# A change to a kernel

A Trainium2 kernel in Tile for eight cores. Each change is traced through the code before it is run; then its result is given, and at the end why.

## The inputs

From the reference program:

~~~python
D_MODEL = 1024
BATCH = 1
SEQ = 2048
DEPTH = 1
CHUNK = 64
Q_BLOCK = 128
EPS = 1e-6
SB_HEADS = 8
SB_HEAD_DIM = 64
SB_WIDTH = SB_HEADS * SB_HEAD_DIM
MLA_HEADS = 8
MLA_NOPE_DIM = 64
MLA_ROPE_DIM = 32
MLA_V_DIM = 64
MLA_Q_LORA = 384
MLA_KV_LORA = 256
MLA_QK_DIM = MLA_NOPE_DIM + MLA_ROPE_DIM
MLA_WIDTH = MLA_HEADS * MLA_V_DIM
ROPE_THETA = 10000.0
N_BRANCH = 2
IN_SPLIT_SIZES = (SB_WIDTH, SB_WIDTH, SB_WIDTH, SB_WIDTH,
                  MLA_Q_LORA, MLA_KV_LORA, MLA_ROPE_DIM, MLA_WIDTH,
                  N_BRANCH * D_MODEL)
IN_COLS = sum(IN_SPLIT_SIZES)
kernel_name = "hybrid_stickbreaking_mla_gated_block"
_drawn_inputs = setup_float32
def setup_float32(seed: int = 0) -> dict:
    key = jax.random.key(0)
    ks = jax.random.split(key, 16)
    f32 = jnp.float32
    def nrm(k, shape, fan_in):
        return jax.random.normal(k, shape, f32) * (fan_in ** -0.5)
    def gain(k, n):
        return 1.0 + 0.01 * jax.random.normal(k, (DEPTH, n), f32)
    return {
        "x": jax.random.normal(ks[0], (BATCH, SEQ, D_MODEL), f32),
        "norm_in_g": gain(ks[1], D_MODEL),
        "w_in": nrm(ks[2], (DEPTH, D_MODEL, IN_COLS), D_MODEL),
        "b_gate": 0.1 * jax.random.normal(ks[3], (DEPTH, N_BRANCH * D_MODEL), f32),
        "q_norm_g": gain(ks[4], MLA_Q_LORA),
        "w_q_up": nrm(ks[5], (DEPTH, MLA_Q_LORA, MLA_HEADS * MLA_QK_DIM), MLA_Q_LORA),
        "kv_norm_g": gain(ks[6], MLA_KV_LORA),
        "w_kv_up": nrm(ks[7], (DEPTH, MLA_KV_LORA, MLA_HEADS * (MLA_NOPE_DIM + MLA_V_DIM)), MLA_KV_LORA),
        "w_o_sb": nrm(ks[8], (DEPTH, SB_WIDTH, D_MODEL), SB_WIDTH),
        "w_o_mla": nrm(ks[9], (DEPTH, MLA_WIDTH, D_MODEL), MLA_WIDTH),
        "w_out": nrm(ks[10], (DEPTH, D_MODEL, D_MODEL), D_MODEL),
        "norm_f_g": 1.0 + 0.01 * jax.random.normal(ks[11], (D_MODEL,), f32),
    }
def setup_float32(seed=0):
    import zlib
    import numpy as np
    out = dict(_drawn_inputs(seed))
    spreads = {}
    factors = {'norm_in_g': 8.0, 'b_gate': 7.292, 'q_norm_g': 8.0, 'kv_norm_g': 8.0, 'norm_f_g': 5.653}
    for name, (base, spread) in spreads.items():
        noise = np.random.default_rng([zlib.crc32(name.encode()), seed]).standard_normal(out[name].shape)
        drawn = base * np.exp(spread * noise) if base else spread * noise
        out[name] = __import__('jax').numpy.asarray(drawn.astype(out[name].dtype))
    for name, factor in factors.items():
        out[name] = (out[name] * factor).astype(out[name].dtype)
    return out
def setup_inputs():
    return {k: jnp.asarray(v).astype(jnp.bfloat16) for k, v in setup_float32(0).items()}
~~~

## The kernel

This version passes the check below.

~~~python
import numpy as np
import ml_dtypes
import concourse.bass as bass
from concourse import mybir
F32 = mybir.dt.float32
BF = mybir.dt.bfloat16
HF = mybir.dt.float16
ALU = mybir.AluOpType
AF = mybir.ActivationFunctionType
AX = mybir.AxisListType
GROUPS = [list(range(8))]
EPS = 1e-6
NEG = -1.0e30
def input_shard_spec():
    return {}
def _rope_table():
    half = 16
    inv = (10000.0 ** (-np.arange(half, dtype=np.float32) / half)).astype(np.float32)
    out = np.zeros((8, 128, 2, 256), np.float32)
    for r in range(8):
        pos = np.concatenate([Q * 512 + r * 64 + np.arange(64) for Q in range(4)]).astype(np.float32)
        ang = inv[:, None] * pos[None, :]
        c, s = np.cos(ang), np.sin(ang)
        for hh in range(4):
            b = hh * 32
            out[r, b:b + 16, 0] = c
            out[r, b + 16:b + 32, 0] = c
            out[r, b:b + 16, 1] = -s
            out[r, b + 16:b + 32, 1] = s
    return out
def _consts():
    c = np.zeros((128, 1344), np.float32)
    c[:, 0:128] = np.eye(128)
    a = np.arange(128)[:, None]
    b = np.arange(128)[None, :]
    c[:, 128:256] = NEG
    key = a // 64 * 64 + (a - 1) % 64
    c[:, 256:384] = np.where(key < b, 0.0, NEG)
    c[0:64, 384:448] = NEG
    c[64:128, 448:512] = NEG
    c[:, 512:640] = np.where(key >= b, 1.0, 0.0)
    c[:, 640:768] = 1.0
    c[:, 960:1088] = np.eye(128, k=1) - np.eye(128)
    c[127, 1088] = 1.0
    c[127, 1216:1344] = 1.0
    c[:, 768:896] = NEG
    c[64:128, 896:960] = NEG
    return c.astype(ml_dtypes.bfloat16)
def kernel(tc, ins, outs):
    nc = tc.nc
    out = outs[0]
    x = ins["x"]
    w_in = ins["w_in"]
    pid = nc.sync.partition_id()
    ET = mybir.EngineType
    class Door:
        def __init__(self, outs_, sems, stream=None):
            self.outs, self.n, self.stream, self.cc = outs_, sems, stream, None
        def send(self, o, i, gather=False):
            if self.cc is None:
                with tc.collective(replica_groups=GROUPS, shared_outs=self.outs, sems=self.n, stream=self.stream) as self.cc:
                    self.sems = list(self.cc.sems)
                    self.go(o, i, gather)
            else:
                self.go(o, i, gather)
        def go(self, o, i, gather):
            s = self.sems.pop(0)
            if gather:
                n = self.cc.remote_dma_broadcast_einops(o, i, remote_sem=s, repeat="R p f -> S p R f")
            else:
                n = self.cc.remote_dma_broadcast_einops(o, i, remote_sem=s, rearrange="R p S f -> S p R f")
            self.cc.wait_inc(s, n, acquire=[o])
    def a2a(*pairs):
        door = Door([o for o, _ in pairs], len(pairs))
        for o, i in pairs:
            door.send(o, i)
    def after(ins_, dep):
        tc.add_manual_dep(ins_.ins, dep.ins.name, mybir.DependencyInfo(mybir.DependencyClass.Sync, mybir.DependencyReason.DATA), reason="queue order of the loads")
    P = tc.sbuf_pool(name="pers", bufs=1)
    man = tc.manual_schedule(engines={ET.PE, ET.Activation, ET.DVE, ET.SP, ET.Pool})
    with P as P, man:
        guard = [tc.psum_pool(name="ps", bufs=1)]
        ps = guard[0].__enter__()
        bank = [ps]
        def zt(name="z", dtype=F32):
            k = len(bank)
            return bank[-1].tile([128, 512 * (4 // mybir.dt.size(dtype))], dtype, name=name, tag="zkb"[k - 1], bufs=(6, 8, 6)[k - 1])
        def banks(name):
            guard.pop().__exit__(None, None, None)
            guard.append(tc.psum_pool(name=name, bufs=1, reuse_waits="tile"))
            bank.append(guard[0].__enter__())
        def split(z, a):
            return z[:].rearrange("p (a b) -> p a b", a=a)
        cst = P.tile([128, 1344], BF, name="cst")
        ident = cst[:, 0:128]
        tri1 = cst[:, 256:384]
        tri2 = cst[:, 128:384]
        mask_m1 = cst[:, 384:448]
        mask_m2 = cst[:, 448:512]
        upto = cst[:, 512:640]
        allk = cst[:, 640:768]
        shd = cst[:, 960:1088]
        sh0 = cst[:, 1088:1216]
        last = cst[:, 1216:1344]
        identh = P.tile([128, 128], HF, name="identh")
        nhalf = P.tile([128, 1], F32, name="nhalf")
        x_sb = P.tile([128, 2, 1024], BF, name="x_sb")
        xT = P.tile([128, 8, 256], HF, name="xT")
        vecT = P.tile([128, 32], F32, name="vecT")
        nQK = P.tile([128, 2048], HF, name="nQK")
        nKQ = P.tile([128, 2048], HF, name="nKQ")
        vN = P.tile([128, 16, 64], HF, name="vN")
        dV = P.tile([128, 16, 64], HF, name="dV")
        nM = P.tile([97, 2, 2048], HF, name="nM")
        vaug = P.tile([128, 16, 65], HF, name="vaug")
        gsig = P.tile([128, 16, 256], HF, name="gsig")
        silug = P.tile([128, 8, 256], HF, name="silug")
        wgr = P.tile([128, 8, 8, 2, 64], BF, name="wgr", tag="wgr", bufs=1)
        wgl = [P.tile([128, 8, 1024], BF, name="wgl0", tag="wgl0", bufs=1)]
        cd = nc.inline_tensor(_consts(), name="cst_tab")
        rd = nc.inline_tensor(_rope_table(), name="rope_tab")
        win_v = w_in[0].rearrange("(k p) c -> p k c", p=128)
        nc.vector.memset(nhalf[:], -0.5)
        nc.gpsimd.memset(nM[96:97, 1, :], 1.0)
        nc.gpsimd.memset(vaug[:, :, 64:65], 2.0)
        L = {3: P.tile([128, 16, 512], HF, name="L3", tag="L3", bufs=1)}
        def qcols(tile, lo, hi, Q, c0):
            return tile[lo:hi, Q * 512 + c0:(Q + 1) * 512]
        soft_list = [(Q, pr) for Q in (3, 2, 1, 0) for pr in range(2 * Q + 1, -1, -1)]
        def softs(n):
            tiles = []
            for Q, pr in soft_list[:n]:
                for i, (kk, qq, lo) in enumerate(((nKQ, nQK, 0), (nQK, nKQ, 64))):
                    kt = 2 * pr + i
                    c0 = max(0, kt - 4 * Q) * 128
                    z = zt("zs")
                    nc.tensor.matmul(z[:, c0:512], kk[lo:lo + 64, kt * 128:(kt + 1) * 128], qcols(qq, lo, lo + 64, Q, c0), start=True, stop=kt < 4 * Q)
                    tiles.append((Q, kt, c0, z))
            for Q, kt, c0, z in tiles:
                if kt >= 4 * Q:
                    nc.tensor.matmul(z[:, c0:c0 + 128], ident, tri1, start=False, stop=True)
            for Q, kt, c0, z in tiles:
                nc.scalar.activation(L[Q][:, kt, c0:512], z[:, c0:512], AF.Softplus)
            del soft_list[:n]
        carry = {}
        def gate(i):
            def unit(e):
                z = zt("zg")
                fused = len(bank) == 3
                b = 8 + (0, 2, 1, 3, 0, 0)[i] * 4 + e
                bias = vecT[:, b:b + 1]
                for k in range(8):
                    lw = wgr[:, k, (i - 4) * 4 + e, :, :] if i >= 4 else wgl[i // 2][:, k, ((i % 2) * 4 + e) * 128:((i % 2) * 4 + e + 1) * 128]
                    nc.tensor.matmul(z[:, 0:256], lw, xT[:, k, :], start=(k == 0), stop=(k == 7))
                if i >= 4:
                    nc.vector.tensor_copy(silug[:, (i - 4) * 4 + e, :], z[:, 0:256])
                elif fused:
                    nc.scalar.activation(gsig[:, i * 4 + e, :], z[:, 0:256], AF.Tanh, bias=bias, scale=0.5)
                else:
                    nc.vector.tensor_scalar(gsig[:, i * 4 + e, :], z[:, 0:256], 0.5, bias, ALU.mult, ALU.add)
            return [lambda e=e: unit(e) for e in range(4)]
        def sums(Q, kt):
            Lq, nk = L[Q], 4 * Q + 4
            if kt == nk - 1:
                carry[Q, kt] = None
            elif kt == nk - 2:
                carry[Q, kt] = (Lq[:, nk - 1, 256:512], 256)
            else:
                s = P.tile([128, 512], HF, name="s", tag="s", bufs=14)
                eng = nc.gpsimd if len(bank) == 3 and Q == 2 else nc.vector
                if kt == nk - 3:
                    eng.memset(s[:, 0:256], 0.0)
                    eng.tensor_tensor(s[:, 256:512], Lq[:, nk - 1, 256:512], Lq[:, nk - 2, 256:512], ALU.add)
                else:
                    eng.tensor_tensor(s[:], carry[Q, kt + 1][0], Lq[:, kt + 1, :], ALU.add)
                carry[Q, kt] = (s[:], 0)
        order = [(Q, kt) for Q in (2, 0, 1) for kt in range(4 * Q + 3, -1, -1)]
        done = [0]
        def soft_ready(Q, kt):
            return all((Q, pr) not in soft_list for pr in range((kt + 1) // 2, 2 * Q + 2))
        def more(n, lim):
            for _ in range(n):
                if done[0] < min(lim, len(order)) and soft_ready(*order[done[0]]):
                    sums(*order[done[0]])
                    done[0] += 1
        def mix(u, v):
            keyed = [((i + 0.5) / len(l), j, f) for j, l in enumerate((u, v)) for i, f in enumerate(l)]
            return [f for _, _, f in sorted(keyed, key=lambda t: t[:2])]
        def pace(units, slots):
            for _ in range(-(-len(units) // slots)):
                if units:
                    units.pop(0)()
        with tc.sbuf_pool(name="ph1", bufs=1) as S:
            wqk = S.tile([128, 8, 1024], BF, name="wqk", tag="wqk", bufs=1)
            wv = S.tile([128, 8, 512], BF, name="wv", tag="wv", bufs=1)
            wc = S.tile([128, 8, 672], BF, name="wc", tag="wc", bufs=1)
            wqu = S.tile([128, 3, 768], BF, name="wqu")
            wkvu = S.tile([128, 2, 1024], BF, name="wkvu")
            rope = S.tile([128, 2, 256], F32, name="rope")
            vec = S.tile([8, 128], BF, name="vec")
            vec2 = S.tile([32, 128], BF, name="vec2")
            st = S.tile([128, 8], F32, name="st")
            wz = S.tile([128, 512], BF, name="wz")
            nc.vector.memset(wz[:], 0.0)
            zw = zt("zw")
            def warm(n, cols=512):
                for _ in range(n):
                    nc.tensor.matmul(zw[:, 0:cols], wz[:, 0:128], wz[:, 0:cols], start=True, stop=True)
            warm(10)
            xv = x[0].rearrange("(t h s) d -> h s t d", t=2, h=2)
            for t in range(2):
                nc.sync.dma_start(out=x_sb[:, t, :], in_=xv[:, bass.ds(pid * 64, 64), t, :])
            nc.scalar.dma_start(out=cst[:], in_=cd[:, :])
            nc.scalar.activation(st[:, 7:8], nhalf[:], AF.Abs_reciprocal_sqrt)
            nc.sync.dma_start(out=vec[0:8, :], in_=ins["norm_in_g"][0].rearrange("(a b) -> a b", b=128))
            for i in range(4):
                nc.sync.dma_start(out=wqk[:, :, i * 256:(i + 1) * 256], in_=win_v[:, :, i * 256:(i + 1) * 256])
            nc.sync.dma_start(out=vec2[0:16, :], in_=ins["b_gate"][0].rearrange("(a b) -> a b", b=128))
            nc.sync.dma_start(out=vec2[16:19, :], in_=ins["q_norm_g"][0].rearrange("(a b) -> a b", b=128))
            nc.sync.dma_start(out=vec2[19:21, :], in_=ins["kv_norm_g"][0].rearrange("(a b) -> a b", b=128))
            nc.sync.dma_start(out=wc[:], in_=win_v[:, :, 2048:2720])
            nc.sync.dma_start(out=wqu[:], in_=ins["w_q_up"][0].rearrange("(k p) c -> p k c", p=128))
            nc.sync.dma_start(out=wkvu[:], in_=ins["w_kv_up"][0].rearrange("(k p) c -> p k c", p=128))
            nc.sync.dma_start(out=wv[:], in_=win_v[:, :, 1024:1536])
            nc.sync.dma_start(out=rope[:], in_=rd[bass.ds(pid, 1), :, :, :].rearrange("o p a b -> (o p) a b"))
            sqj = S.tile([128, 2, 1024], BF, name="sqj", tag="sM", bufs=1)
            nc.vector.tensor_copy(identh[:], ident)
            vp = zt("vp", BF)
            nc.tensor.transpose(vp[:, 0:8], vec[0:8, :], cst[0:8, 0:8])
            dg = S.tile([128, 2, 128], HF, name="dg")
            hps = []
            def squares(t):
                nc.scalar.activation(sqj[:, t, 0:512], x_sb[:, t, 0:512], AF.Square, accum_out=st[:, t:t + 1])
                nc.vector.scalar_tensor_tensor(sqj[:, t, 512:1024], x_sb[:, t, 512:1024], 1.0, x_sb[:, t, 512:1024], ALU.mult, ALU.mult, accum_out=st[:, 2 + t:3 + t])
                nc.vector.tensor_scalar(st[:, 2 + t:3 + t], st[:, 2 + t:3 + t], 1.0 / 1024, EPS, ALU.mult, ALU.add)
            def scales(t):
                nc.scalar.activation(st[:, 4 + t:5 + t], st[:, t:t + 1], AF.Abs_reciprocal_sqrt, scale=1.0 / 1024, bias=st[:, 2 + t:3 + t])
            def diagonal(t):
                nc.vector.tensor_scalar(dg[:, t, :], identh[:], st[:, 4 + t:5 + t], None, ALU.mult)
            def turned(t):
                hp = [zt("hp") for _ in range(2)]
                hps.append(hp)
                for k in range(8):
                    o = mid[:, t * 128:t * 128 + 128] if k == 4 else hp[k // 4][:, k % 4 * 128:k % 4 * 128 + 128]
                    nc.tensor.matmul(o, x_sb[:, t, k * 128:(k + 1) * 128], dg[:, t, :], start=True, stop=True)
                for k in range(5, 8):
                    nc.scalar.activation(xT[:, k, t * 128:(t + 1) * 128], hp[1][:, (k - 4) * 128:(k - 3) * 128], AF.Copy, scale=vecT[:, k:k + 1])
            def gains(t, k):
                nc.vector.tensor_tensor(xT[:, k:k + 2, t * 128:(t + 1) * 128], split(hps[t][0], 4)[:, k:k + 2], vecT[:, k:k + 2].unsqueeze(2).to_broadcast([128, 2, 128]), ALU.mult)
            mid = zt("mid")
            squares(0)
            scales(0)
            squares(1)
            diagonal(0)
            warm(3, 256)
            scales(1)
            nc.vector.tensor_copy(vecT[:, 0:8], vp[:, 0:8])
            turned(0)
            gains(0, 0)
            diagonal(1)
            warm(3, 256)
            turned(1)
            warm(2, 256)
            gains(0, 2)
            gains(1, 0)
            gains(1, 2)
            nc.vector.tensor_scalar(xT[:, 4, :], mid[:, 0:256], vecT[:, 4:5], None, ALU.mult)
            def pair(name="z"):
                return [zt(name) for _ in range(2)]
            def quarter(z, e):
                return z[e // 2][:, e % 2 * 256:e % 2 * 256 + 256]
            def heads(z, dst, cols, scale=1.0):
                dv = dst[:, :, cols].rearrange("p (a e) f -> p a e f", e=2)
                for e in range(2):
                    for a in range(2):
                        o, v = dv[:, a * 2:a * 2 + 2, e, :], split(z[a], 2)[e * 64:e * 64 + 64]
                        got = nc.vector.tensor_scalar_mul(o, v, scale) if a else nc.scalar.mul(o, v, scale)
                return got
            sQK = S.tile([128, 8, 256], HF, name="sQK")
            for i in range(2):
                z = pair()
                for e in range(4):
                    c0 = (i * 4 + e) * 128
                    for k in range(8):
                        nc.tensor.matmul(quarter(z, e), wqk[:, k, c0:c0 + 128], xT[:, k, :], start=(k == 0), stop=(k == 7))
                qk_done = heads(z, sQK[i * 64:(i + 1) * 64], slice(0, 256), 0.125 if i == 0 else 1.0)
            rQK = S.tile([128, 8, 256], HF, name="rQK")
            rKQ = S.tile([128, 8, 256], HF, name="rKQ")
            a2a((rQK[:], sQK[:]), (rKQ[0:64], sQK[64:128]), (rKQ[64:128], sQK[0:64]))
            wg = S.tile([128, 8, 1024], BF, name="wg", tag="wqk", bufs=1)
            for i in range(2):
                d = nc.sync.dma_start(out=wgl[0][:, :, i * 512:(i + 1) * 512], in_=win_v[:, :, 3232 + i * 1024:3744 + i * 1024])
                after(d, qk_done)
            for i in range(2):
                d = nc.sync.dma_start(out=wg[:, :, i * 512:(i + 1) * 512], in_=win_v[:, :, (1536, 2720)[i]:(2048, 3232)[i]])
                after(d, qk_done)
            vp = zt("vp2", BF)
            nc.tensor.transpose(vp[:, 0:21], vec2[0:21, :], cst[0:21, 0:21])
            nc.vector.tensor_copy(vecT[:, 8:29], vp[:, 0:21])
            nc.vector.tensor_scalar_mul(vecT[:, 8:24], vecT[:, 8:24], 0.5)
            gsc = S.tile([128, 5], F32, name="gsc")
            nc.vector.tensor_scalar_mul(gsc[:, 0:3], vecT[:, 24:27], float(np.sqrt(384.0 / 96.0)))
            nc.vector.tensor_scalar_mul(gsc[:, 3:5], vecT[:, 27:29], 16.0)
            ones = S.tile([128, 128], BF, name="ones")
            nc.vector.memset(ones[:], 1.0)
            wkr = S.tile([128, 8, 64], BF, name="wkr")
            nc.vector.tensor_copy(wkr[:, :, 0:32], wc[:, :, 640:672])
            nc.vector.tensor_copy(wkr[:, :, 32:48], wc[:, :, 656:672])
            nc.vector.tensor_copy(wkr[:, :, 48:64], wc[:, :, 640:656])
            wqr = S.tile([128, 3, 2, 8, 32], BF, name="wqr")
            wqu_v = wqu[:].rearrange("p k (h e) -> p k h e", e=96)
            wqn = S.tile([128, 3, 8, 64], BF, name="wqn")
            wkn = S.tile([128, 2, 8, 64], BF, name="wkn")
            wkv_v = wkvu[:].rearrange("p k (h e) -> p k h e", e=128)
            for j in range(3):
                nc.vector.tensor_copy(wqn[:, j], wqu_v[:, j, :, 0:64])
            for j in range(2):
                nc.vector.tensor_copy(wkn[:, j], wkv_v[:, j, :, 0:64])
            for j in range(3):
                nc.vector.tensor_copy(wqr[:, j, 0, :, :], wqu_v[:, j, :, 64:96])
                nc.vector.tensor_copy(wqr[:, j, 1, :, 0:16], wqu_v[:, j, :, 80:96])
                nc.vector.tensor_copy(wqr[:, j, 1, :, 16:32], wqu_v[:, j, :, 64:80])
            for _ in range(3):
                nc.vector.memset(zt("skip")[:, 0:1], 0.0)
            latA, latB = pair("latA"), pair("latB")
            dsts = [quarter(latA, 0), quarter(latA, 1), quarter(latA, 2), quarter(latB, 0), quarter(latB, 1), quarter(latA, 3)[0:64]]
            sq = S.tile([128, 5, 256], BF, name="sq")
            for j in (0, 1, 2, 5, 3, 4):
                for k in range(8):
                    lw = wkr[:, k, :] if j == 5 else wc[:, k, j * 128:(j + 1) * 128]
                    nc.tensor.matmul(dsts[j], lw, xT[:, k, :], start=(k == 0), stop=(k == 7))
                if j == 1:
                    nc.scalar.activation(sq[:, 0:2, :], split(latA[0], 2), AF.Square)
                if j == 5:
                    nc.scalar.activation(sq[:, 2, :], dsts[2], AF.Square)
            nc.scalar.activation(sq[:, 3:5, :], split(latB[0], 2), AF.Square)
            sM = S.tile([96, 8, 512], HF, name="sM", tag="sM", bufs=1)
            kt1 = S.tile([32, 256], F32, name="kt1")
            kt2 = S.tile([32, 256], F32, name="kt2")
            nc.vector.tensor_tensor(kt1[:], dsts[5][0:32], rope[0:32, 0, :], ALU.mult)
            nc.vector.tensor_tensor(kt2[:], dsts[5][32:64], rope[32:64, 1, :], ALU.mult)
            nc.vector.tensor_tensor(kt1[:], kt1[:], kt2[:], ALU.add)
            for eng, o, i, hi in ((nc.gpsimd, nKQ, rKQ, 0), (nc.vector, nQK, rQK, 0), (nc.gpsimd, nQK, rQK, 1), (nc.vector, nKQ, rKQ, 1)):
                ov = o[hi * 64:hi * 64 + 64].rearrange("p (q r f) -> p q r f", q=4, r=8)
                iv = i[hi * 64:hi * 64 + 64].rearrange("p r (q f) -> p q r f", q=4)
                if eng is nc.vector:
                    eng.tensor_copy(ov, iv)
                else:
                    eng.tensor_copy(ov[:, :, :, 1:64], iv[:, :, :, 0:63])
                    eng.tensor_copy(ov[:, :, :, 0:1], iv[:, :, :, 63:64])
            sV = [S.tile([128, 8, 2, 2, 64], HF, name=f"sV{b}") for b in range(2)]
            def vrows(z, b, t):
                nc.scalar.copy(sV[b][:, :, t, 0, :], z.rearrange("p (a b) -> p a b", a=8))
            def vdup(b):
                nc.gpsimd.tensor_copy(sV[b][0:64, :, :, 1, :], sV[b][64:128, :, :, 0, :])
                nc.gpsimd.tensor_copy(sV[b][64:128, :, :, 1, :], sV[b][0:64, :, :, 0, :])
            def values(b):
                return rVV[:, b], sV[b][:].rearrange("p s t v f -> p s (t v f)")
            zv = [ps.tile([128, 512], F32, name=f"zv{t}", tag=("pvs", "pvm")[t], bufs=1) for t in range(2)]
            for t in range(2):
                for k in range(8):
                    nc.tensor.matmul(zv[t][:], xT[:, k, t * 128:(t + 1) * 128], wv[:, k, :], start=(k == 0), stop=(k == 7))
                if t == 0:
                    for b, js in ((0, (0, 1, 2)), (1, (3, 4))):
                        for i, j in enumerate(js):
                            nc.tensor.matmul(quarter(latB, 2 + b), ones[:], sq[:, j, :], start=(i == 0), stop=(i == len(js) - 1))
            cn = S.tile([128, 5, 256], HF, name="cn")
            inv = S.tile([128, 2, 256], F32, name="inv")
            nc.vector.tensor_scalar(inv[:, 0, :], quarter(latB, 2), 384.0 * EPS, None, ALU.add)
            nc.vector.tensor_scalar(inv[:, 1, :], quarter(latB, 3), 256.0 * EPS, None, ALU.add)
            nc.scalar.activation(inv[:], inv[:], AF.Abs_reciprocal_sqrt)
            for j in (3, 4, 0, 1, 2):
                nc.vector.scalar_tensor_tensor(cn[:, j, :], dsts[j], gsc[:, j:j + 1], inv[:, 0 if j < 3 else 1, :], ALU.mult, ALU.mult)
            for t in range(2):
                vrows(zv[t][:], 0, t)
            nc.gpsimd.tensor_copy(sM[64:96, :, 256:512], kt1[:].unsqueeze(1).to_broadcast([32, 8, 256]))
            vdup(0)
            z = pair()
            for t in range(2):
                for j in range(2):
                    nc.tensor.matmul(z[t][:], cn[:, 3 + j, t * 128:(t + 1) * 128], wkv_v[:, j, :, 64:128], start=(j == 0), stop=(j == 1))
            for t in range(2):
                vrows(z[t][:], 1, t)
            vdup(1)
            z = pair()
            for e in range(4):
                for j in range(2):
                    nc.tensor.matmul(quarter(z, e), wkn[:, j, e * 2:e * 2 + 2, :], cn[:, 3 + j, :], start=(j == 0), stop=(j == 1))
            heads(z, sM[0:64], slice(256, 512))
            softs(1)
            z = pair()
            for v in range(2):
                for q4 in range(2):
                    for j in range(3):
                        nc.tensor.matmul(quarter(z, v * 2 + q4), wqr[:, j, v, q4 * 4:q4 * 4 + 4, :], cn[:, j, :], start=(j == 0), stop=(j == 2))
            r1 = S.tile([128, 2, 256], HF, name="r1")
            r2 = S.tile([128, 2, 256], HF, name="r2")
            nc.vector.tensor_tensor(r1[:], split(z[0], 2), rope[:, 0, :].unsqueeze(1).to_broadcast([128, 2, 256]), ALU.mult)
            nc.vector.tensor_tensor(r2[:], split(z[1], 2), rope[:, 1, :].unsqueeze(1).to_broadcast([128, 2, 256]), ALU.mult)
            for i in range(4):
                (nc.vector if i < 2 else nc.gpsimd).tensor_tensor(sM[64:96, :, 0:256].rearrange("p (q i) f -> p i q f", i=4)[:, i], r1[i * 32:(i + 1) * 32], r2[i * 32:(i + 1) * 32], ALU.add)
            z = pair()
            for e in range(4):
                for j in range(3):
                    nc.tensor.matmul(quarter(z, e), wqn[:, j, e * 2:e * 2 + 2, :], cn[:, j, :], start=(j == 0), stop=(j == 2))
            heads(z, sM[0:64], slice(0, 256))
            rM = S.tile([96, 8, 512], HF, name="rM", tag="wc", bufs=1)
            rVV = S.tile([128, 2, 8, 256], HF, name="rVV", tag="wv", bufs=1)
            a2a(values(0), values(1), (rM[:], sM[:]))
            for k in range(8):
                nc.gpsimd.tensor_copy(wgr[:, k].rearrange("p h b d -> p b h d"), wg[:, k, :].rearrange("p (b h d) -> p b h d", b=2, h=8))
            def assemble_qk():
                for i in range(2):
                    got = nc.vector.tensor_copy(nM[0:96, i, :].rearrange("p (q r f) -> p q r f", q=4, r=8), rM[:, :, i * 256:(i + 1) * 256].rearrange("p r (q f) -> p q r f", q=4))
                return got
            def assemble_v():
                for b in range(2):
                    rv = rVV[:, b].rearrange("p r (t v f) -> p t v r f", t=2, v=2)
                    for hi in range(2):
                        for par in range(2):
                            o = (vaug[:, :, 0:64] if b else vN[:]).rearrange("p (t q j) f -> p t q j f", t=2, q=2)
                            for t in range(2):
                                nc.gpsimd.tensor_copy(o[hi * 64:hi * 64 + 64, t, par], rv[hi * 64:hi * 64 + 64, t, par ^ hi, hi::2, :])
            units = gate(0) + gate(1)
            banks("ps2")
            got = None
            while len(soft_list) > 12:
                softs(2 - len(soft_list) % 2)
                pace(units, (len(soft_list) - 12) // 2 + 1)
                if got is None and len(soft_list) <= 15:
                    got = assemble_qk()
            assemble_v()
        with tc.sbuf_pool(name="ph2", bufs=1, reuse_waits="tile") as S:
            wgl.append(S.tile([128, 8, 1024], BF, name="wgl1", tag="wgl1", bufs=1))
            for Q in (1, 2, 0):
                L[Q] = S.tile([128, 4 * Q + 4, 512], HF, name=f"L{Q}", tag=f"L{Q}", bufs=1)
            for Q in (2, 1, 0):
                for i in (1, 3):
                    nc.gpsimd.memset(L[Q][:, 4 * Q + i, (i - 1) * 128:i * 128], 0.0)
            wo = S.tile([128, 2, 4, 1024], BF, name="wo")
            gfb = S.tile([128, 512], BF, name="gfb")
            x4 = S.tile([128, 4, 512], BF, name="x4")
            pvs, pvm = {}, {}
            osend = [S.tile([128, 8, 64], BF, name=f"os{t}") for t in range(4)]
            orecv = [S.tile([128, 8, 64], BF, name=f"or{t}") for t in range(4)]
            def tanhs(Q):
                cols = slice(Q * 64, Q * 64 + 64)
                th = S.tile([128, 8, 64], HF, name="th", tag="th", bufs=2)
                def silu():
                    nc.scalar.activation(th[:], silug[:, :, cols], AF.Tanh, scale=0.5)
                def sig():
                    nc.scalar.activation(gsig[:, 0:8, cols], gsig[:, 0:8, cols], AF.Tanh)
                    nc.vector.scalar_tensor_tensor(silug[:, :, cols], th[:], 1.0, silug[:, :, cols], ALU.add, ALU.mult)
                return [silu, sig]
            def diffv():
                for t in range(2):
                    zz = zt("zd")[:]
                    nc.tensor.matmul(zz, shd, vN[:, t * 8:(t + 1) * 8, :], start=True, stop=False)
                    if t == 0:
                        nc.tensor.matmul(zz[:, 64:512], sh0, vN[:, 0:7, :], start=False, stop=True)
                    else:
                        nc.tensor.matmul(zz, sh0, vN[:, 7:15, :], start=False, stop=True)
                    nc.vector.tensor_copy(dV[:, t * 8:(t + 1) * 8], zz.rearrange("p (a b) -> p a b", a=8))
            def sb_tile(Q, pr, i, w):
                kt = 2 * pr + i
                c0 = max(0, kt - 4 * Q) * 128
                z = zt("zb")
                ca = None if Q == 3 else carry[Q, kt]
                nc.tensor.matmul(z[:, c0:512], upto, L[Q][:, kt, c0:512], start=True, stop=ca is None)
                if ca is not None:
                    c1 = max(c0, ca[1])
                    nc.tensor.matmul(z[:, c1:512], allk, ca[0][:, c1 - ca[1]:], start=False, stop=True)
                if Q == 3 and kt > 0:
                    row = L[Q][64:65, kt - 1, c0:512]
                    nc.vector.scalar_tensor_tensor(row, z[0:1, c0:512], 30000.0, row, ALU.min, ALU.add)
                nc.scalar.activation(w[:, i, c0:512], z[:, c0:512], AF.Exp, scale=-1.0)
            def sb_pv(Q, pr, w):
                if Q not in pvs:
                    pvs[Q] = bank[2].tile([128, 512], F32, name="pvs", tag="pvs", bufs=1)[:, 0:256].rearrange("p (a b) -> p a b", a=4)
                for i in (1, 0):
                    kt = 2 * pr + i
                    for j in range(max(0, kt - 4 * Q), 4):
                        nc.tensor.matmul(pvs[Q][:, j, :], w[:, i, j * 128:(j + 1) * 128], dV[:, kt, :], start=(kt == 4 * Q + 3 and j == 3), stop=False)
                        if kt == 0:
                            jt = 4 * Q + j
                            nc.tensor.matmul(pvs[Q][:, j, :], last, vN[:, jt, :], start=False, stop=(j == 3))
            def mla_z(Q, pr):
                diag = pr >= 2 * Q
                p = S.tile([128, 2, 512], BF, name="p", tag="p", bufs=3)
                for i in range(2):
                    kt = 2 * pr + i
                    c0 = max(0, kt - 4 * Q) * 128
                    z = zt("zm")
                    nc.tensor.matmul(z[:, c0:512], nM[:, 1, kt * 128:(kt + 1) * 128], nM[:, 0, Q * 512 + c0:(Q + 1) * 512], start=True, stop=not diag)
                    if diag:
                        nc.tensor.matmul(z[:, c0:c0 + 64], ident, mask_m2, start=False, stop=True)
                    nc.scalar.activation(p[:, i, c0:512], z[:, c0:512], AF.Exp)
                return p
            def mla_pv(Q, pr, p):
                if Q not in pvm:
                    pvm[Q] = bank[2].tile([128, 512], F32, name="pvm", tag="pvm", bufs=1)[:, 0:260].rearrange("p (a b) -> p a b", a=4)
                for i in range(2):
                    kt = 2 * pr + i
                    for j in range(max(0, kt - 4 * Q), 4):
                        nc.tensor.matmul(pvm[Q][:, j, :], p[:, i, j * 128:(j + 1) * 128], vaug[:, kt, :], start=(kt == 0 and j == 0), stop=(kt == 4 * Q + 3))
            def mla_max(Q):
                mc = S.tile([128, 4, 4], F32, name="mc", tag="mc", bufs=2)
                mb = S.tile([128, 4], HF, name="mb", tag="mb", bufs=2)
                wide = 4
                nch = (4 * Q + 4) // wide
                def unit(j, c):
                    n = min(wide, 4 * Q + j + 1 - c * wide)
                    z = zt("zx")
                    for h in range(0, n, 4):
                        m = min(4, n - h)
                        fin = c == nch - 1 and h + 4 >= n
                        nc.tensor.matmul(z[:, h * 128:(h + m) * 128], nM[0:96, 0, (4 * Q + j) * 128:(4 * Q + j + 1) * 128], nM[0:96, 1, (c * wide + h) * 128:(c * wide + h + m) * 128], start=True, stop=not fin)
                        if fin:
                            nc.tensor.matmul(z[:, n * 128 - 64:n * 128], ident, mask_m1, start=False, stop=True)
                    nc.vector.tensor_reduce(mc[:, j, c:c + 1], z[:, 0:n * 128], AX.X, ALU.max)
                def most():
                    nc.vector.tensor_reduce(mb[:], mc[:, :, 0:nch], AX.X, ALU.max)
                def turn():
                    mt = zt("mt")
                    for j in range(4):
                        nc.tensor.matmul(mt[0:1, j * 128:(j + 1) * 128], mb[:, j:j + 1], ident, start=True, stop=True)
                    nc.vector.tensor_scalar_mul(nM[96:97, 0, Q * 512:(Q + 1) * 512], mt[0:1, 0:512], -1.0)
                parts = [(j, c) for j in range(4) for c in range(nch)]
                if Q < 2:
                    return [lambda a=a, b=b: (unit(*a), unit(*b)) for a, b in zip(parts[::2], parts[1::2])] + [most, turn]
                return [lambda a=a: unit(*a) for a in parts] + [most, turn]
            def finish_quad(Q):
                ob = S.tile([128, 4, 128], BF, name="ob", tag="ob", bufs=2)
                rec = S.tile([128, 4, 1], F32, name="rec", tag="rec", bufs=2)
                nc.vector.reciprocal(rec[:], pvm[Q][:, :, 64:65])
                if Q == 1:
                    nc.scalar.mul(ob[:, :, 0:64], pvs[Q], 0.5)
                else:
                    nc.vector.tensor_scalar_mul(ob[:, :, 0:64], pvs[Q], 0.5)
                nc.vector.tensor_tensor(ob[:, :, 64:128], pvm[Q][:, :, 0:64], rec[:].to_broadcast([128, 4, 64]), ALU.mult)
                def turn():
                    tr = zt("tr", BF)
                    for j in range(4):
                        nc.tensor.transpose(tr[:, j * 128:(j + 1) * 128], ob[:, j, :], ident)
                    (nc.scalar.copy if Q == 1 else nc.vector.tensor_copy)(osend[Q][:], tr[:, 0:512].rearrange("p (a b) -> p a b", a=8))
                    door_o.send(orecv[Q][:], osend[Q][:])
                return turn
            class Final:
                def __init__(self, Q):
                    self.Q = Q
                    self.cols = slice(Q * 64, Q * 64 + 64)
                    self.og = S.tile([128, 2, 4, 64], BF, name="og", tag="og", bufs=2)
                    self.mT = S.tile([128, 8, 64], BF, name="mT", tag="mT", bufs=2)
                    self.st = S.tile([128, 4], F32, name="st2", tag="st2", bufs=2)
                    self.tt = [S.tile([128, 8, 64], BF, name=f"tt{h}", tag=f"tt{h}", bufs=2) for h in range(2)]
                def gated(self):
                    for br in range(2):
                        b = slice(br * 64, br * 64 + 64)
                        for par in range(2):
                            eng = nc.gpsimd if self.Q == 1 and br == 1 else nc.vector
                            eng.tensor_tensor(self.og[par * 64:par * 64 + 64, br], orecv[self.Q][b, par::2, :], silug[b, par::2, self.cols], ALU.mult)
                def y(self, h):
                    self.columns(h)
                    self.merge(h)
                def columns(self, h):
                    z = self.zy = zt("y")
                    for br in range(2):
                        for c in range(4):
                            for hp in range(4):
                                o = (br * 4 + c) * 64
                                nc.tensor.matmul(z[:, o:o + 64], wo[:, br, hp, (h * 4 + c) * 128:(h * 4 + c + 1) * 128], self.og[:, br, hp, :], start=(hp == 0), stop=(hp == 3))
                def merge(self, h):
                    t, z = self.tt[h], self.zy
                    nc.vector.scalar_tensor_tensor(t[:], gsig[:, h * 8:h * 8 + 8, self.cols], 1.0, z[:, 0:512].rearrange("p (a f) -> p a f", a=8), ALU.add, ALU.mult)
                    nc.vector.tensor_tensor(self.mT[:, h * 4:h * 4 + 4, :], t[:, 0:4], t[:, 4:8], ALU.add)
                def project(self):
                    self.product()
                    self.residual()
                def product(self):
                    self.z = zt("zo")
                    for ct in range(8):
                        for half in range(2):
                            nc.tensor.matmul(self.z[half * 64:half * 64 + 64, 0:512], self.mT[:, ct, :], wout[:, ct, half * 512:(half + 1) * 512], start=(ct == 0), stop=(ct == 7))
                def residual(self):
                    self.r = S.tile([128, 512], F32, name="r", tag="r", bufs=2)
                    j2 = S.tile([128, 512], BF, name="j2", tag="j2", bufs=1)
                    nc.vector.scalar_tensor_tensor(self.r[:], self.z[:, 0:512], 0.5, x4[:, self.Q, :], ALU.mult, ALU.add)
                    nc.scalar.activation(j2[:], self.r[:], AF.Square, accum_out=self.st[:, 0:1])
                def norm(self):
                    Q, st = self.Q, self.st
                    for a, b in ((0, 64), (64, 0)):
                        nc.vector.tensor_scalar(st[a:a + 64, 1:2], st[b:b + 64, 0:1], 1.0 / 1024, EPS, ALU.mult, ALU.add)
                    nc.vector.scalar_tensor_tensor(st[:, 3:4], st[:, 0:1], 1.0 / 1024, st[:, 1:2], ALU.mult, ALU.add)
                    nc.gpsimd.tensor_tensor(st[:, 2:3], st[:, 3:4], nhalf[:], ALU.pow)
                    self.of = S.tile([128, 512], BF, name="of", tag="of", bufs=2)
                    nc.vector.scalar_tensor_tensor(self.of[:], self.r[:], st[:, 2:3], gfb[:], ALU.mult, ALU.mult)
                def gather(self):
                    Q = self.Q
                    ev = evs[Q]
                    for hp_ in (slice(0, 64), slice(64, 128)) if Q < 2 else (slice(0, 128),):
                        door_f[Q].send(ev[hp_], self.of[hp_], gather=True)
                    for half in range(2):
                        ov = out[0, Q * 512:(Q + 1) * 512, half * 512:(half + 1) * 512].rearrange("(r p) d -> p r d", p=64)
                        nc.sync.dma_start(out=ov, in_=ev[half * 64:half * 64 + 64])
                def units(self):
                    return [self.gated, lambda: self.y(0), lambda: self.y(1), self.project, self.norm, self.gather]
            for i in range(2):
                d = nc.sync.dma_start(out=wgl[1][:, :, i * 512:(i + 1) * 512], in_=win_v[:, :, 3744 + i * 1024:4256 + i * 1024])
                after(d, got)
            for i in range(2):
                d = nc.sync.dma_start(out=wo[:, i], in_=ins[("w_o_sb", "w_o_mla")[i]][0].rearrange("(h p) c -> p h c", p=128))
                after(d, got)
            for half in range(2):
                hp_ = slice(half * 64, half * 64 + 64)
                nc.sync.dma_start(out=gfb[hp_], in_=ins["norm_f_g"][half * 512:(half + 1) * 512].rearrange("(o d) -> o d", o=1).to_broadcast([64, 512]))
                for Q in range(4):
                    nc.sync.dma_start(out=x4[hp_, Q, :], in_=x_sb[(Q % 2) * 64:(Q % 2) * 64 + 64, Q // 2, half * 512:(half + 1) * 512])
            units = mix(mla_max(3), gate(4) + gate(5))
            while soft_list:
                softs(min(2, len(soft_list)))
                pace(units, len(soft_list) // 2 + 1)
            diffv()
            banks("ps3")
            wout = P.tile([128, 8, 1024], BF, name="wout", tag="wgl0", bufs=1)
            nc.sync.dma_start(out=wout[:], in_=ins["w_out"][0].rearrange("(k p) c -> p k c", p=128))
            def steps(*lists):
                return [lambda l=l: [u() for u in l] for l in lists]
            def pause(n):
                return [lambda: None] * n
            f = {Q: None for Q in range(4)}
            def final(Q):
                f[Q] = Final(Q)
                return f[Q].units()
            work = {
                3: lambda: mix(gate(2) + gate(3), mla_max(2)),
                2: lambda: mix(mla_max(1), tanhs(3) + pause(1) + final(3)) + mla_max(0),
                0: lambda: tanhs(2),
                1: lambda: (lambda t: steps(t[:1], final(2)[:1] + t[1:] + tanhs(1), [lambda: f[2].y(0)], [lambda: f[2].y(1)], [lambda: f[2].project()] + final(0)[:1], [lambda: f[2].norm(), lambda: f[2].gather()], [], [lambda: f[0].y(0)]))(tanhs(0)),
            }
            def landing(Qs):
                for Q in Qs:
                    evp, evt = {3: (P, "L3"), 2: (S, "L2"), 1: (P, "wgr"), 0: (S, "wgl1")}[Q]
                    evs[Q] = evp.tile([128, 8, 512], BF, name="ev", tag=evt, bufs=1)
                door = Door([evs[Q][:] for Q in Qs], len(Qs) + 2 * (0 in Qs), stream="out")
                for Q in Qs:
                    door_f[Q] = door
            evs, door_f = {}, {}
            door_o = Door([o[:] for o in orecv], 4)
            prev = None
            for Q in (3, 2, 0, 1):
                n = 2 * Q + 2
                units = work[Q]()
                slots = 2 * n
                for i in range(n):
                    w = S.tile([128, 2, 512], HF, name="w", tag="w", bufs=3)
                    sb_tile(Q, n - 1 - i, 1, w)
                    if Q < 3:
                        sb_tile(Q, n - 1 - i, 0, w)
                    if prev:
                        sb_pv(prev[0], prev[2], prev[3])
                    pace(units, slots)
                    slots -= 1
                    if Q == 3:
                        sb_tile(Q, n - 1 - i, 0, w)
                    p = mla_z(Q, i)
                    if prev:
                        mla_pv(prev[0], prev[1], prev[4])
                        if prev[0] != Q:
                            turn = finish_quad(prev[0])
                            if Q == 1:
                                units[1:2] = steps([turn, units[1]])
                            else:
                                units.insert(min(2, len(units)), turn)
                            if Q != 1:
                                landing({2: (3,), 0: (2, 0, 1)}[Q])
                    if Q < 3 or i >= 1:
                        ahead = (0 if Q == 3 else order.index((Q, 2 * (n - 1 - i)))) + 11
                        more(max(0, min(3, ahead - done[0])), 40)
                    pace(units, slots)
                    slots -= 1
                    prev = (Q, i, n - 1 - i, w, p)
            f[1] = Final(1)
            sb_pv(1, 0, prev[3])
            mla_pv(1, 3, prev[4])
            turn = finish_quad(1)
            f[0].columns(1)
            turn()
            f[0].merge(1)
            f[0].product()
            f[1].gated()
            f[0].residual()
            f[0].norm()
            f[0].gather()
            f[1].y(0)
            f[1].y(1)
            f[1].project()
            f[1].norm()
            f[1].gather()
            guard.pop().__exit__(None, None, None)
~~~

## The check

Each version is built for the chip and then run in the instruction-level simulator with its race detector on. The run must end, and the outputs must be finite and agree with the reference within bounds. A version can fail by a data race, a semaphore race, a deadlock, NaN or inf, wrong values, a read of memory that it has not written, or a refusal by the build. The simulator fills memory that was never written with NaN and refuses most reads of bytes that still belong to an earlier tile. Tile gives a tile its slot at its first write; tiles of one tag take their slots in the order in which the code first writes them, while other ready work may be reordered; a deadlock over slots is found when the kernel is built. The race detector takes semaphore waits and drains, with what follows from them, as order. Queue order serves between TensorE's matmuls and transposes, except in the row-tile case below; on another engine it does not order a compute instruction's write after an earlier compute instruction's read, whatever the distance. It also counts as data races, when nothing orders them, two engines on one PSUM bank and 32-partition quadrant, reads included; two matmuls from different row tiles of one tiling mode into one bank and quadrant; and two Pool instructions in which different Q7 cores both read or both write the same 16 partitions, the cores being counted from each operand's start partition. A wait on an engine's compute instruction covers its earlier compute instructions. Most reads of SBUF or PSUM bytes last written under another tensor's name are refused, padding included.

## Change 1, to the kernel above

~~~diff
--- before.py
+++ after.py
@@ -2,6 +2,7 @@
 import ml_dtypes
 import concourse.bass as bass
 from concourse import mybir
+from concourse.libnrt import PhysicalAddress, get_dma_mask_from_physical, logical_to_physical_core_id
 F32 = mybir.dt.float32
 BF = mybir.dt.bfloat16
 HF = mybir.dt.float16
@@ -70,6 +71,18 @@
             else:
                 n = self.cc.remote_dma_broadcast_einops(o, i, remote_sem=s, rearrange="R p S f -> S p R f")
             self.cc.wait_inc(s, n, acquire=[o])
+    def to_first(door, pairs):
+        sems = [door.sems.pop(0) for _ in pairs]
+        for arm in tc.SwitchCoreId([ET.Pool]):
+            rank = arm.logical % 8
+            phys = [logical_to_physical_core_id(arm.logical - rank + r, arm.node_id_4) for r in range(8)]
+            masks = [get_dma_mask_from_physical(p, phys[0]) for p in phys]
+            dst = PhysicalAddress.from_phys(phys[0], node_id=arm.node_id_4)
+            for s, (o, i) in zip(sems, pairs):
+                door.cc.remote_dma(o[:, rank, :], i, remote_sem=s, pid=dst.pnc, routing_id=dst.rid, dma_engine_mask=masks[rank])
+            if rank == 0:
+                for s, (o, i) in zip(sems, pairs):
+                    door.cc.wait_inc(s, sum(m.bit_count() for m in masks), acquire=[o])
     def a2a(*pairs):
         door = Door([o for o, _ in pairs], len(pairs))
         for o, i in pairs:
@@ -597,8 +610,10 @@
                 def gather(self):
                     Q = self.Q
                     ev = evs[Q]
-                    for hp_ in (slice(0, 64), slice(64, 128)) if Q < 2 else (slice(0, 128),):
-                        door_f[Q].send(ev[hp_], self.of[hp_], gather=True)
+                    if Q < 2:
+                        to_first(door_f[Q], [(ev[hp_], self.of[hp_]) for hp_ in (slice(0, 64), slice(64, 128))])
+                    else:
+                        door_f[Q].send(ev[:], self.of[:], gather=True)
                     for half in range(2):
                         ov = out[0, Q * 512:(Q + 1) * 512, half * 512:(half + 1) * 512].rearrange("(r p) d -> p r d", p=64)
                         nc.sync.dma_start(out=ov, in_=ev[half * 64:half * 64 + 64])
~~~

### Trace

1. The diff, hunk by hunk.
   - Hunk 1 imports `PhysicalAddress`, `get_dma_mask_from_physical` and `logical_to_physical_core_id`. No buffer is touched.
   - Hunk 2 adds `to_first(door, pairs)`. It pops one semaphore of the door per pair, opens `tc.SwitchCoreId([ET.Pool])`, sends each `i` into `o[:, rank, :]` on `phys[0]`, and calls `wait_inc` only under `if rank == 0`.
   - Hunk 3 alters `Final.gather`. For `Q < 2` the two half sends go through `to_first`; for Q = 2 and 3 one `send(ev[:], self.of[:], gather=True)` remains. The two output DMAs after it, `nc.sync.dma_start(out=ov, in_=ev[...])`, are unchanged. The tiles involved are `evs[0]` (pool S, tag `wgl1`), `evs[1]` (pool P, tag `wgr`) and `of`.

2. Does the door have its `sems` list and its `cc` when `to_first` runs? `landing((2, 0, 1))` makes one door with `len(Qs) + 2 * (0 in Qs)` = 3 + 2 = 5 semaphores. `self.sems` is set only in `send`, and `self.cc` gets its collective only there. In the work list of pass 1, `f[2].gather()` comes before the tail's `f[0].gather()` and `f[1].gather()`. The call for Q = 2 is still a `send`, so it opens the collective and pops one. Q = 0 pops two and Q = 1 pops two: 5 of 5. That `send` closes the question of the missing attribute.

3. Shapes. For half 0, `o` is `ev[0:64]`, that is [64, 8, 512]. `o[:, rank, :]` is [64, 512], and `i` is `self.of[0:64]`, [64, 512]. For half 1 both take partitions 64 to 127. Rank 0 writes index 0, rank 3 index 3, rank 7 index 7, so the eight cores fill disjoint 512-column slices and the union is the whole of `ev` on the destination. The layout equals what the output view `(r p) d -> p r d` expects, with r the sending rank. Both operands are BF, so no cast is asked for. Legal as far as the printed lines show.

4. Does the wait on rank 0 count correctly? The wait is `sum(m.bit_count() for m in masks)`, with `masks[r]` taken from `p = phys[r]` to `phys[0]`, and each sender uses `masks[rank]`. If a sender posts one increment per engine in its mask, the eight senders together post exactly that sum. Each half has its own semaphore, so two halves cannot fill each other's count. The Trainium skill's DMA page, on why a DMA increments its semaphore by 16, warns against two in-flight DMAs sharing a semaphore and taking an intermediate count as landed; here a single full sum per semaphore is waited on. What the mask function returns, and whether `remote_dma` posts one increment per bit, is left out of the text. No mismatch shows in the printed code.

5. Can a sender write into rank 0's `ev` before rank 0 has freed the slot? The collective declares `shared_outs=[evs[2][:], evs[0][:], evs[1][:]]` and is opened by the Q = 2 send on every core. The old path for Q = 0 and 1 relied on the same opening. The destination ranges on rank 0 are the ones declared there. No new exposure is seen on core 0.

6. Is `of` overwritten while a send still reads it? `of` has two slots. They are taken by Q = 3, 2, 0, 1 in that order, and Q = 1 is the last taker. It takes the slot of Q = 2, whose send is the unchanged broadcast. The slot of Q = 0's `of` has no later taker. So the new sends' reads have no later writer.

7. Now ranks 1 to 7. Who writes `evs[0]` and `evs[1]` there? The arms of all eight ranks address `pid=dst.pnc, routing_id=dst.rid`, with `dst` built from `phys[0]`. By hand: in the arm with rank 0, slice 0 goes to core 0; in the arm with rank 3, slice 3 goes to core 0; in the arm with rank 7, slice 7 goes to core 0. No arm names `phys[1]` to `phys[7]` as a destination. Before the change, the send with `repeat="R p f -> S p R f"` wrote every core's `ev`. So on seven cores no instruction in the program writes `evs[0]` or `evs[1]` at all.

8. Who reads them there? The loop `for half in range(2)` in `gather` stands outside the `SwitchCoreId` block and has no rank condition. On rank 5, for Q = 0, SP issues a DMA of `ev[0:64]`, 64 x 8 x 512 elements, to `out[0, 0:512, 0:512]`, then `ev[64:128]`. The same follows for Q = 1 with `out[0, 512:1024, ...]`. So ranks 1 to 7 read the whole of two tiles that nothing wrote.

9. What do those bytes hold? `evs[0]` takes tag `wgl1`, whose single slot (`bufs=1`) was filled by the DMAs into `wgl[1]` (`win_v[:, :, 3744 + i * 1024:...]`). `evs[1]` takes tag `wgr`, filled by the Pool copies into `wgr[:, k]`. Sizes match: 8 x 512 BF is 8 KiB per partition, inside `wgl1`'s 16 KiB and `wgr`'s 16 KiB. So on ranks 1 to 7 the bytes were last written under the names `wgl1` and `wgr`, and are now read under `ev`. The check refuses exactly this read. If opening the collective were to clear the old ownership, the bytes would still be unwritten for `ev`, which is the same class of failure.

10. Could something on those ranks order or supply the data anyway? `wait_inc(..., acquire=[o])` sits under `if rank == 0`, so the other arms neither wait nor acquire. Nothing downstream writes `ev`. Order is not the matter: no schedule delivers the data, since no sender targets those cores. Even with the reads allowed, `out` on ranks 1 to 7 would hold gate weights in rows 0 to 1023. Whether outputs of those ranks are compared is left out of the text.

11. The remaining place, Q = 2 and 3: `door_f[Q].send(ev[:], self.of[:], gather=True)` replaces a loop over `(slice(0, 128),)`, the same range with one semaphore. Equivalent.

12. Weighing. The arithmetic on core 0 holds as far as it is printed: five semaphores, disjoint slices, and a wait summed over the senders' masks. The fault is on the seven other cores, where the unconditional output DMAs of Q = 0 and then Q = 1 read tiles that no instruction fills. It is met on every schedule. The first meeting is expected at `f[0].gather()`, when SP on a rank above 0 reads `evs[0]` over bytes of `wgl1`. Wrong values would come only after that. What speaks for a pass is the chance that the simulator judges only the first core or treats the declared shared outputs as written. The forecast is a refused read of another tile's data.

Verdict before the run: it reads memory that it has not written, or goes out of bounds (chance of passing: 17 in 100).

### Result

The version read memory that it had not written, or went out of bounds.

~~~text
concourse.bass_interp.WorkerFailure: Worker process crashed during simulation: 2 (exit code 1), 3 (exit code 1), 4 (exit code 1), 5 (exit code 1), 6 (exit code 1), 7 (exit code 1), 8 (exit code 1)
Worker 2 raised RuntimeError: Attempt to read data for sbuf tensor ev_1799 (id: 143) accessed memory that's potentially conflicting with
- wgl1_699 (line 447, id: 57)
(The other workers' errors are in this exception's `raised`, and on stderr.)
~~~

## Trying a fix

Steps 7 to 9 found this. Workers 2 to 8 are ranks 1 to 7, worker 1 being the spared destination; `ev_1799` is `evs[0]` over `wgl1_699`. One cure is that the two stores run only on rank 0, so its arm issues them, for Q = 1 too.

~~~diff
--- before.py
+++ after.py
@@ -72,5 +72,5 @@
                 n = self.cc.remote_dma_broadcast_einops(o, i, remote_sem=s, rearrange="R p S f -> S p R f")
             self.cc.wait_inc(s, n, acquire=[o])
-    def to_first(door, pairs):
+    def to_first(door, pairs, store):
         sems = [door.sems.pop(0) for _ in pairs]
         for arm in tc.SwitchCoreId([ET.Pool]):
@@ -84,4 +84,5 @@
                 for s, (o, i) in zip(sems, pairs):
                     door.cc.wait_inc(s, sum(m.bit_count() for m in masks), acquire=[o])
+                store(nc.gpsimd)
     def a2a(*pairs):
         door = Door([o for o, _ in pairs], len(pairs))
@@ -611,11 +612,13 @@
                     Q = self.Q
                     ev = evs[Q]
+                    def store(eng):
+                        for half in range(2):
+                            ov = out[0, Q * 512:(Q + 1) * 512, half * 512:(half + 1) * 512].rearrange("(r p) d -> p r d", p=64)
+                            eng.dma_start(out=ov, in_=ev[half * 64:half * 64 + 64])
                     if Q < 2:
-                        to_first(door_f[Q], [(ev[hp_], self.of[hp_]) for hp_ in (slice(0, 64), slice(64, 128))])
+                        to_first(door_f[Q], [(ev[hp_], self.of[hp_]) for hp_ in (slice(0, 64), slice(64, 128))], store)
                     else:
                         door_f[Q].send(ev[:], self.of[:], gather=True)
-                    for half in range(2):
-                        ov = out[0, Q * 512:(Q + 1) * 512, half * 512:(half + 1) * 512].rearrange("(r p) d -> p r d", p=64)
-                        nc.sync.dma_start(out=ov, in_=ev[half * 64:half * 64 + 64])
+                        store(nc.sync)
                 def units(self):
                     return [self.gated, lambda: self.y(0), lambda: self.y(1), self.project, self.norm, self.gather]
~~~

Ranks 1 to 7 no longer read `evs[0]` or `evs[1]`. On rank 0 the stores wait inside the arm for that arm's counts; its Pool then waits for peers whose Q = 0 sends need nothing later from it, so no cycle appears. The risks are the mask sum being the wrong count, which the first fault would have hidden, a Pool DMA inside an arm, and a check that also compares rows 0 to 1023 on the other ranks. Chance of passing: 62 in 100.

The patched version passed the check.

The pass confirms the guarded stores, the mask sum as a count in the simulator, and that rows 0 to 1023 of `out` may stay unwritten on ranks 1 to 7; it was not run on a chip. The fault is cured and the send to one core kept. Given up is the SP queue for these stores: rank 0's Pool now waits for the peers' data before its Q = 1 `pow` and sends.

## Why change 1 failed

The rule, from the check, is that most reads of SBUF or PSUM bytes last written under another tensor's name are refused. Before the change the send with `repeat="R p f -> S p R f"` filled `ev` on all eight cores, and that protected the unconditional output loop.

`wait_inc(..., acquire=[o])` under `if rank == 0` only announces a count. Reads after the switch wait for it on every rank, but on ranks 1 to 7 the join pads the count without any data arriving.

On a chip, by the code, the read would simply copy stale gate weights into those ranks' `out`, while rank 0 gets its full data (not run). Only the checker objects.

The trace in hindsight. The forecast of the trace was right, and steps 7 to 9 decided it.

One inference in step 10 is false: that ranks 1 to 7 do not wait because `wait_inc` sits under `if rank == 0`. The call executes nothing in any arm, and the failing version's output DMAs stand after the join, so they wait on every rank for the largest count over the arms. The step's conclusion stands, since no wait can supply data that no sender aims at those cores.

Step 4 rested on left-out lines, the mask function and the increments per bit. The patched version runs the same sends and announces the same counts, and its stores on rank 0 wait for them, which settles the count in the simulator. Step 12 left open that only the first core might be judged, or that declared shared outputs count as written; seven crashed workers settle both against it for reads. Step 10's doubt about which outputs are compared is answered by the pass: ranks 1 to 7 leave rows 0 to 1023 of `out` unwritten, and this is accepted.

To carry over. When a broadcast to all cores becomes a send to one core, check on every other core each remaining read of the receiving tile: who writes those bytes there, under that name, before the read.
